# A change to a kernel

A Trainium2 kernel in Tile for eight cores. Each change is traced through the code before it is run; then its result is given, and at the end why.

## The inputs

From the reference program:

~~~python
D_MODEL = 1024
BATCH = 1
SEQ = 256
DEPTH = 2
D_MIX = 2 * D_MODEL
D_SSD = D_MIX // 2
SSD_HEAD_DIM = 64
SSD_HEADS = D_SSD // SSD_HEAD_DIM
SSD_GROUPS = 2
SSD_HEADS_PER_GROUP = SSD_HEADS // SSD_GROUPS
SSD_STATE = 128
SSD_CHUNK = 128
CONV_WIDTH = 4
D_CONV = D_SSD + 2 * SSD_GROUPS * SSD_STATE
D_SGU = D_MIX - D_SSD
SGU_HEAD_DIM = 128
SGU_HEADS = D_SGU // SGU_HEAD_DIM
SGU_CHUNK = 128
D_IN_PROJ = D_SSD + D_CONV + SSD_HEADS + 2 * D_SGU
D_FF = 3584
N_EXPERTS = 8
TOP_K = 2
N_DENSE = (DEPTH + 1) // 2
N_MOE = DEPTH // 2
EPS = 1e-6
kernel_name = 'hymba_style_ssd_gmlp_moe_trunk'
_drawn_inputs = setup_float32
def setup_float32(seed: int = 0) -> dict:
    key = jax.random.key(0)
    ks = jax.random.split(key, 24)
    f32 = jnp.float32
    def nrm(k, shape, scale):
        return jax.random.normal(k, shape, f32) * scale
    def gain(k, shape):
        return 1.0 + 0.02 * jax.random.normal(k, shape, f32)
    dt0 = jnp.exp(jax.random.uniform(ks[5], (DEPTH, SSD_HEADS), f32, np.log(1e-3), np.log(1e-1)))
    dt_bias = dt0 + jnp.log(-jnp.expm1(-dt0))
    a_log = jnp.log(jax.random.uniform(ks[6], (DEPTH, SSD_HEADS), f32, 1.0, 16.0))
    return {
        'x': jax.random.normal(ks[0], (BATCH, SEQ, D_MODEL), f32),
        'norm_mix_g': gain(ks[1], (DEPTH, D_MODEL)),
        'w_in': nrm(ks[2], (DEPTH, D_MODEL, D_IN_PROJ), D_MODEL ** -0.5),
        'conv_w': nrm(ks[3], (DEPTH, CONV_WIDTH, D_CONV), CONV_WIDTH ** -0.5),
        'conv_b': nrm(ks[4], (DEPTH, D_CONV), 0.02),
        'dt_bias': dt_bias,
        'a_log': a_log,
        'd_skip': gain(ks[7], (DEPTH, SSD_HEADS)),
        'ssd_norm_g': gain(ks[8], (DEPTH, D_SSD)),
        'sgu_norm_g': gain(ks[9], (DEPTH, D_SGU)),
        'sgu_norm_b': nrm(ks[10], (DEPTH, D_SGU), 0.02),
        'w_spatial': nrm(ks[11], (DEPTH, SGU_HEADS, SGU_CHUNK, SGU_CHUNK), SGU_CHUNK ** -0.5),
        'b_spatial': gain(ks[12], (DEPTH, SGU_HEADS, SGU_CHUNK)),
        'sgu_out_g': gain(ks[13], (DEPTH, D_SGU)),
        'w_out': nrm(ks[14], (DEPTH, D_MIX, D_MODEL), D_MIX ** -0.5),
        'norm_ffn_g': gain(ks[15], (DEPTH, D_MODEL)),
        'ffn_w_gate': nrm(ks[16], (N_DENSE, D_MODEL, D_FF), D_MODEL ** -0.5),
        'ffn_w_up': nrm(ks[17], (N_DENSE, D_MODEL, D_FF), D_MODEL ** -0.5),
        'ffn_w_down': nrm(ks[18], (N_DENSE, D_FF, D_MODEL), D_FF ** -0.5),
        'moe_w_router': nrm(ks[19], (N_MOE, D_MODEL, N_EXPERTS), D_MODEL ** -0.5),
        'moe_w_gate': nrm(ks[20], (N_MOE, N_EXPERTS, D_MODEL, D_FF), D_MODEL ** -0.5),
        'moe_w_up': nrm(ks[21], (N_MOE, N_EXPERTS, D_MODEL, D_FF), D_MODEL ** -0.5),
        'moe_w_down': nrm(ks[22], (N_MOE, N_EXPERTS, D_FF, D_MODEL), D_FF ** -0.5),
        'final_norm_g': gain(ks[23], (D_MODEL,)),
    }
def setup_float32(seed=0):
    import zlib
    import numpy as np
    out = dict(_drawn_inputs(seed))
    spreads = {}
    factors = {'d_skip': 2.914, 'sgu_norm_g': 4.143, 'sgu_norm_b': 2.927, 'final_norm_g': 2.905}
    for name, (base, spread) in spreads.items():
        noise = np.random.default_rng([zlib.crc32(name.encode()), seed]).standard_normal(out[name].shape)
        drawn = base * np.exp(spread * noise) if base else spread * noise
        out[name] = __import__('jax').numpy.asarray(drawn.astype(out[name].dtype))
    for name, factor in factors.items():
        out[name] = (out[name] * factor).astype(out[name].dtype)
    return out
def setup_inputs():
    return {k: jnp.asarray(v).astype(jnp.bfloat16) for k, v in setup_float32(0).items()}
~~~

## The kernel

This version passes the check below. Parts that the changes do not touch are left out, as marked.

~~~python
from concourse import mybir
import concourse.bass as bass
from concourse.masks import make_identity
AX = ("core_a", "core_b", "hbm")
G = [list(range(8))]
bf = mybir.dt.bfloat16
f32 = mybir.dt.float32
i32 = mybir.dt.int32
ALU = mybir.AluOpType
ACT = mybir.ActivationFunctionType
X = mybir.AxisListType.X
EPS = 1e-6
DEPTH_DMA = 4
def input_shard_spec():
    v = (None, AX)
    return {
        "norm_ffn_g": v, "dt_bias": v, "a_log": v, "d_skip": v, "ssd_norm_g": v,
        "sgu_norm_g": v, "sgu_norm_b": v, "sgu_out_g": v,
        "w_spatial": (None, AX, None, None), "b_spatial": (None, AX, None),
        "ffn_w_gate": (None, None, AX), "ffn_w_up": (None, None, AX), "ffn_w_down": (None, AX, None),
        "moe_w_router": (None, AX, None),
        "moe_w_gate": (None, None, None, AX), "moe_w_up": (None, None, None, AX),
        "moe_w_down": (None, None, AX, None),
        "final_norm_g": (AX,),
    }
def kernel(tc, ins, outs):
    nc = tc.nc
    V, S, PE, PL = nc.vector, nc.scalar, nc.tensor, nc.gpsimd
# ... lines 29 to 34 left out
    ):
# ... lines 36 to 38 left out
        SYNC = mybir.DependencyInfo(mybir.DependencyClass.Sync, mybir.DependencyReason.DATA)
        hist = []
        pend = []
        def wload(o, i):
            pend.append((o, i))
            if not hold[0]:
                flush()
        hold = [False]
        def flush(n=None, after=None):
            n = len(pend) if n is None else n
            while pend and n > 0:
                n -= 1
                d = issue(*pend.pop(0))
                if after is not None:
                    tc.add_manual_dep(d.ins, after.ins.name, SYNC, reason="pace")
                    after = None
        def issue(o, i):
            d = nc.sync.dma_start(out=o, in_=i)
            depth = 8 if len(hist) < 20 else DEPTH_DMA
            if len(hist) >= depth:
                tc.add_manual_dep(d.ins, hist[-depth].ins.name, SYNC, reason="throttle")
            hist.append(d)
            return d
        idb = cp.tile([128, 128], bf, name="idb")
        make_identity(nc, idb[:])
        idf = cp.tile([128, 128], f32, name="idf")
        make_identity(nc, idf[:])
        LT = cp.tile([128, 128], f32, name="LT")
        PL.memset(LT[:], 1.0)
        PL.affine_select(LT[:], LT[:], [[1, 128]], ALU.is_ge, 0.0, base=0, channel_multiplier=-1)
        MN = cp.tile([128, 128], f32, name="MN")
        PL.memset(MN[:], 0.0)
        PL.affine_select(MN[:], MN[:], [[1, 128]], ALU.is_ge, -1e30, base=0, channel_multiplier=-1)
        epsc = cp.tile([128, 1], f32, name="epsc")
        V.memset(epsc[:], EPS)
        dum = cp.tile([128, 1], f32, name="dum")
        ltb = cp.tile([128, 128], bf, name="ltb")
        PL.memset(ltb[:], 1.0)
        PL.affine_select(ltb[:], ltb[:], [[1, 128]], ALU.is_gt, 0.0, base=0, channel_multiplier=-1)
        iota9 = cp.tile([128, 9], f32, name="iota9")
        PL.iota(iota9[:], [[1, 9]], base=0, channel_multiplier=0, allow_small_or_imprecise_dtypes=True)
        iot = cp.tile([128, 512], mybir.dt.float16, name="iot")
        PL.iota(iot[:], [[1, 512]], base=0, channel_multiplier=0, allow_small_or_imprecise_dtypes=True)
        def tabload():
            S.add_instruction(mybir.InstLoadActFuncSet(name=nc.get_next_instruction_name(), ins=[], outs=[], act_func_set_id=6))
        ms = tc.manual_schedule(engines={mybir.EngineType.PE, mybir.EngineType.Activation, mybir.EngineType.DVE, mybir.EngineType.Pool, mybir.EngineType.SP})
        ms.__enter__()
        pz = wk.tile([128, 4, 1040], f32, name="pz")
        def slab(i, n=1040):
            return pz[:, i, 0:n]
        dg = cp.tile([128, 16, 128], bf, name="dg")
        dgf = dg[:].rearrange("p a b -> p (a b)")
        xt = slab(1, 1024).bitcast(bf).rearrange("p (c d) -> p c d", c=2)
        xr = ins["x"][0].rearrange("(c p) d -> p c d", p=128)
        for c in range(2):
            wload(xt[:, c], xr[:, c])
        xs = wk.tile([128, 2, 128], bf, name="xs")
        g0r = cp.tile([16, 128], bf, name="g0r")
        prc = cp.tile([96, 128], bf, name="prc")
        prb = cp.tile([24, 128], bf, name="prb")
        prow = cp.tile([64, 128], bf, name="prow")
        V.memset(prow[:], 0.0)
        S.dma_start(out=g0r[:], in_=ins["norm_mix_g"].rearrange("l (k p) -> (l k) p", p=128))
        S.dma_start(out=prc[:], in_=ins["conv_w"].rearrange("l k (c p) -> (l k c) p", p=128))
        S.dma_start(out=prb[:], in_=ins["conv_b"].rearrange("l (c p) -> (l c) p", p=128))
        tabload()
        ss0 = sm.tile([128, 2], f32, name="ss0")
# ... lines 106 to 108 left out
        bcs = cp.tile([128, 12], bf, name="bcs")
        for i, n in enumerate(("dt_bias", "a_log", "d_skip")):
            PL.dma_start(out=bcs[:, 4 * i:4 * i + 4], in_=ins[n].rearrange("a b -> (a b)").partition_broadcast(128))
        wsr = cp.tile([128, 2, 128], bf, name="wsr")
        S.dma_start(out=wsr[:], in_=ins["w_spatial"].rearrange("l h i j -> i (l h) j"))
        bsB = cp.tile([128, 2, 128], bf, name="bsB")
        S.dma_start(out=bsB[:], in_=ins["b_spatial"].rearrange("l h i -> (l h i)").partition_broadcast(128).rearrange("p (l i) -> p l i", l=2))
        S.dma_start(out=xs[:], in_=xr[:, :, bass.ds(pida * 128, 128)])
        for r, n in ((38, "ssd_norm_g"), (40, "sgu_norm_g"), (42, "sgu_norm_b"), (44, "sgu_out_g"), (46, "norm_ffn_g")):
            PL.dma_start(out=prow[r:r + 2], in_=ins[n][:, :])
        PL.dma_start(out=prow[49:50], in_=ins["final_norm_g"].rearrange("(a b) -> a b", a=1))
        wrt = cp.tile([128, 8], bf, name="wrt")
        PL.dma_start(out=wrt[:], in_=ins["moe_w_router"][0])
        win, winx, wout, gu, guf, dn = [], [], [], [], [], []
        goff = (pid // 4) * 128
        def load_mixer(l):
            w = wp.tile([128, 8, 770], bf, name=f"win{l}", tag="win", bufs=1)
            wi = ins["w_in"][l].rearrange("(k p) f -> p k f", p=128)
            for dst, n, off in ((640, 128, pid * 128 + 3600), (768, 2, pid * 2 + 2560), (512, 128, pid * 128 + 2576), (0, 128, pid * 128 + 1024),
                                (128, 128, goff + 2048), (256, 128, goff + 2304),
                                (384, 128, pid * 128)):
                for kk in ((0, 8),) if n == 2 else ((0, 4), (4, 8)):
                    wload(w[:, kk[0]:kk[1], dst:dst + n], wi[:, kk[0]:kk[1], bass.ds(off, n)])
            win.append(w)
        def load_wout(l):
            w = wp.tile([128, 2, 1024], bf, name=f"wout{l}", tag="wout", bufs=2)
            for i in range(2):
                wload(w[:, i, :], ins["w_out"][l][bass.ds(pid * 128 + 1024 * i, 128), :])
            wout.append(w)
        NG, ND = 5, 4
        gub = [wp.tile([128, 7232], bf, name=f"gub{i}") for i in range(NG)]
        dnb = [wp.tile([128, 4, 1024], bf, name=f"dnb{i}") for i in range(ND)]
        for t in gub:
            V.memset(t[:, 7168:7232], 0.0)
        dnb.append(wp.tile([128, 4, 1024], bf, name="dnb4"))
        for t in dnb:
            V.memset(t[0:64, 3], 0.0)
        pzb = pz[:].rearrange("p a b -> p (a b)").bitcast(bf)
        gub.append(pzb[:, 0:7232])
        gslot = [0, 1, 2, 3, 4, 0, 5, 2, 3]
        actb = [wp.tile([128, 4, 256], bf, name=f"act{i}") for i in range(2)]
        for t in actb:
            V.memset(t[0:64, 3], 0.0)
        GW, TW, UW = (0, 128, 256), 384, (512, 640, 768)
        dslot = [0, 1, 2, 3, 4, 0, 5, 1, 2]
        gsrc = [(ins["ffn_w_gate"][0], ins["ffn_w_up"][0])] + [(ins["moe_w_gate"][0, e], ins["moe_w_up"][0, e]) for e in range(8)]
        dsrc = [ins["ffn_w_down"][0]] + [ins["moe_w_down"][0, e] for e in range(8)]
        def load_gu():
            if len(gu) > 8:
                return
            tf = gub[gslot[len(gu)]]
            t = tf[:, 0:7168].rearrange("p (k f) -> p k f", k=8)
            for h, src in zip((0, 448), gsrc[len(gu)]):
                r = src.rearrange("(k p) f -> p k f", p=128)
                for kk in range(0, 8, 2):
                    wload(t[:, kk:kk + 2, h:h + 448], r[:, kk:kk + 2, :])
            gu.append(t)
            guf.append(tf)
        def load_dn():
            if len(dn) > 8:
                return
            t, d_ = dnb[dslot[len(dn)]], dsrc[len(dn)]
            for k in range(3):
                wload(t[:, k], d_[k * 128 + 64:k * 128 + 192, :])
            wload(t[64:128, 3], d_[0:64, :])
            dn.append(t)
        load_mixer(0)
        load_wout(0)
# ... lines 177 to 179 left out
        oneb = cp.tile([128, 256], bf, name="oneb")
        V.memset(oneb[:], 1.0)
        def rs_act(src, shape, scale, name, pool=None):
            t = (pool or sm).tile(shape, f32, name="rln" + name)
            S.activation(t[:], src, ACT.Ln, scale=scale, bias=epsc[:])
            o = (pool or sm).tile(shape, f32, name="rex" + name)
            S.activation(o[:], t[:], ACT.Exp, scale=-0.5)
            return o
        def table(f):
            if f == ACT.Ln:
                tabload()
            else:
                S.activation(dum[:], epsc[:], f)
        from contextlib import contextmanager
        @contextmanager
        def exchange(*outs):
            with tc.collective(replica_groups=G, shared_outs=[o if isinstance(o, bass.AP) else o[:] for o in outs], sems=len(outs)) as cc:
                left = list(zip(outs, cc.sems))
                def send(src, ag):
                    dst, r = left.pop(0)
                    d_ = dst if isinstance(dst, bass.AP) else dst[:]
                    s_ = src if isinstance(src, bass.AP) else src[:]
                    if ag:
                        cc.remote_dma_broadcast_einops(d_, s_, remote_sem=r, repeat="R p f -> S p R f")
                    else:
                        cc.remote_dma_broadcast_einops(d_, s_, remote_sem=r, rearrange="R p S f -> S p R f")
                    return lambda: cc.wait_inc(r, 16, acquire=[d_])
# ... lines 207 to 209 left out
        misc = mi_cm.__enter__().tile([128, 512], f32, name="misc")
        pp_cm = tc.psum_pool(name="pp", bufs=7)
        pp = pp_cm.__enter__()
        def warm(n):
            for _ in range(n):
                PE.matmul(misc[:, 0:256], lhsT=idb[:], rhs=oneb[:, 0:256], start=True, stop=True)
        def bank(dt=f32, n=512):
            return pp.tile([128, n], dt, name="ps", tag="ps")
        pb = bank(bf, 1024)
        PE.transpose(pb[:, 0:16], g0r[:], idb[0:16, 0:16])
        g0c = cp.tile([128, 16], f32, name="g0c")
        V.tensor_copy(g0c[:], pb[:, 0:16])
        hT = wk.tile([128, 8, 146], f32, name="hT0", tag="hT", bufs=2)[:].rearrange("p a b -> p (a b)")[:, 0:1024].bitcast(bf).rearrange("p (k t) -> p k t", k=8)
# ... lines 223 to 229 left out
        bcf = cp.tile([128, 12], f32, name="bcf")
        pc = cp.tile([128, 64], f32, name="pc")
        pch = cp.tile([128, 64], f32, name="pch")
        dcol = cp.tile([128, 2], f32, name="dcol")
        hres = wk.tile([128, 256], f32, name="hres0", tag="hres", bufs=2)
        wsT = cp.tile([128, 2, 128], bf, name="wsT")
        RR = cp.tile([128, 2, 128], f32, name="R")
        def params0():
            S.activation(bcf[:, 4:8], bcs[:, 4:8], ACT.Exp)
            V.tensor_scalar_mul(bcf[:, 4:8], bcf[:, 4:8], -1.0)
        def params1():
            pb = bank(bf, 1024)
            PE.transpose(pb[:, 0:96], prc[:], idb[0:96, 0:96])
            PE.transpose(pb[:, 96:120], prb[:], idb[0:24, 0:24])
            pcv = cp.tile([128, 10, 12], f32, name="pcv")
            V.tensor_copy(pcv[:].rearrange("p a c -> p (a c)"), pb[:, 0:120])
            for i, o in enumerate((pidv, pidv // 4 + 8, pidv // 4 + 10)):
                V.tensor_copy(pc[:, 8 + 8 * i:16 + 8 * i].unsqueeze(2), pcv[:, 0:8, bass.ds(o, 1)])
                V.tensor_copy(pc[:, 32 + 2 * i:34 + 2 * i].unsqueeze(2), pcv[:, 8:10, bass.ds(o, 1)])
            V.tensor_copy(pc[:, 48:49], g0c[:, bass.ds(pidv + 8, 1)])
        def diags(l):
            for i in range(3):
                for k in range(4):
                    V.tensor_scalar_mul(dg[:, i * 5 + k], idb[:], pc[:, 8 + i * 8 + l * 4 + k:9 + i * 8 + l * 4 + k])
                    yield
                V.tensor_scalar_mul(dg[:, i * 5 + 4], idb[:], pc[:, 32 + 2 * i + l:33 + 2 * i + l])
                yield
            if l == 0:
                dsr = bcf[:, 8:12].rearrange("p (l h) -> p h l", h=2)
                V.tensor_scalar_mul(dcol[0:64], dsr[0:64, 0], 0.5)
                V.tensor_scalar_mul(dcol[64:128], dsr[64:128, 1], 0.5)
            V.tensor_scalar_mul(dg[:, 15], idb[:], dcol[:, l:l + 1])
        def params2():
            pb = bank(bf, 1024)
            PE.transpose(pb[:, 0:64], prow[:], idb[0:64, 0:64])
            V.tensor_copy(pc[:, 38:48], pb[:, 38:48])
            V.tensor_copy(pc[:, 49:50], pb[:, 49:50])
            V.tensor_scalar_mul(pch[:, 38:48], pc[:, 38:48], 0.5)
        def params3():
            px = bank(bf, 1024)
            for c in range(2):
                PE.transpose(px[:, c * 128:c * 128 + 128], xs[:, c], idb[:])
            S.copy(hres[:], px[:, 0:256])
            pw = bank(bf, 1024)
            for l in range(2):
# ... lines 275 to 280 left out
        def gains(l):
            V.tensor_scalar_mul(wout[l][:, 0], wout[l][:, 0], pch[:, 38 + l:39 + l])
            V.tensor_scalar_mul(wout[l][:, 1], wout[l][:, 1], pc[:, 44 + l:45 + l])
        def rows(cols, n, p=None, off=0):
            p = p or bank()
            for j in range(n):
                PE.matmul(p[:, off + j * 128:off + j * 128 + 128], lhsT=cols[:, j:j + 1].to_broadcast([128, 128]), rhs=idf[:], start=True, stop=True)
            return p
        MX = wk.tile([128, 3080], f32, name="MX")
# ... lines 290 to 293 left out
        def temp(shape, dt, name, bufs=1):
            if name not in MXO:
                return wk.tile(shape, dt, name=name, bufs=bufs)
            o, n = MXO[name]
            v = MX[:, o:o + n]
            if dt == bf:
                v = v.bitcast(bf)
            return v if len(shape) == 2 else v.rearrange("p (a b) -> p a b", a=shape[1])
        def mixer(l, hT, ssum, hres):
            w = win[l]
            z0, z1 = [slab(2 + i).rearrange("p (r f) -> p r f", r=8) for i in range(2)]
            vsa = wk.tile([128, 8, 4], f32, name="vsa")
            hTn = wk.tile([128, 1168], f32, name="hTg", tag="hT", bufs=2)[:, 0:1168 if l else 1040].rearrange("p (r f) -> p r f", r=8)
            with exchange(vsa, z0, z1, hTn) as send:
                return mixer_body(l, hT, ssum, hres, w, z0, z1, vsa, hTn, send)
        def mixer_body(l, hT, ssum, hres, w, z0, z1, vsa, hTn, send):
            T = temp
# ... lines 311 to 319 left out
            warm(2)
            rp = rows(rs, 2)
            if l == 0:
                dgs = diags(0)
# ... lines 324 to 326 left out
            def proj(off):
                p = bank()
                for k in range(8):
                    PE.matmul(p[:, 0:256], lhsT=w[:, k, off:off + 128], rhs=hT[:, k, 0:256], start=k == 0, stop=k == 7)
                return p
# ... lines 332 to 334 left out
            ab = sm.tile([128, 4], f32, name="ab")
# ... lines 336 to 352 left out
            S.activation(us[:], us[:], ACT.Gelu)
            table(ACT.Tanh if l == 9 else ACT.Exp)
            xp = T([128, 3, 260], bf, "xp")
            V.memset(xp[:, :, 0:3], 0.0)
# ... lines 357 to 360 left out
            for c in range(2):
                jk = sm.tile([128, 128], f32, name="jk", bufs=1)
# ... lines 363 to 379 left out
            DT = T([128, 4, 128], bf, "DT")
# ... lines 381 to 384 left out
            def ln_stats():
# ... lines 386 to 392 left out
                TT, TS = PL.tensor_tensor, PL.tensor_scalar
# ... lines 394 to 417 left out
            def conv(i):
                p = bank()
                for k in range(4):
                    PE.matmul(p[:, 0:256], lhsT=dg[:, i * 5 + k], rhs=xp[:, i, k:k + 256], start=k == 0, stop=False)
                PE.matmul(p[:, 0:256], lhsT=dg[:, i * 5 + 4], rhs=oneb[:, 0:256], start=False, stop=True)
                th = T([128, 256], f32, "th", 2)
                S.activation(th[:], p[:, 0:256], ACT.Tanh, scale=0.5)
                return p, th
            def convout(i, p, th):
                V.scalar_tensor_tensor(xc[:, i], th[:], 1.0, p[:, 0:256], op0=ALU.add, op1=ALU.mult)
# ... lines 428 to 440 left out
            def zproj(k0):
                for k in range(k0, k0 + 4):
                    PE.matmul(pz[:, 0:256], lhsT=w[:, k, 384:512], rhs=hT[:, k, 0:256], start=k == 0, stop=k == 7)
# ... lines 444 to 455 left out
            else:
                wx = wp.tile([128, 6160], bf, name="wx", tag="win", bufs=1)
                winx.append(wx)
                dnb.append(wx[:, 0:4096].rearrange("p (k d) -> p k d", k=4))
                PL.memset(dnb[5][0:64, 3], 0.0)
                load_dn()
            xdt = T([128, 2, 128], bf, "xdt")
# ... lines 463 to 475 left out
            def scores(c):
                V.scalar_tensor_tensor(sc[:, 2 * c:2 * c + 2], pcb[:, c * 128:c * 128 + 128].unsqueeze(1).to_broadcast([128, 2, 128]), 0.25, DT[:, 2 * c:2 * c + 2], op0=ALU.mult, op1=ALU.mult)
# ... lines 478 to 513 left out
            def sums(i):
                for c in range(2):
                    PE.matmul(pss[i][:, c:c + 1], lhsT=sq[:, i, c * 128:c * 128 + 128], rhs=oneb[:, 0:1], start=True, stop=True)
            def outproj(i, m2):
                p = bank()
                for mm in range(2):
                    m = 2 * m2 + mm
                    PE.matmul(p[:, mm * 256:mm * 256 + 256], lhsT=wout[l][:, i, m * 128:m * 128 + 128], rhs=y[:, i], start=True, stop=True)
                return p
            def evac(i, m2, p):
                dst = pays[i][:, 2 * m2:2 * m2 + 2, 0:128].bitcast(bf)
                src = p[:].rearrange("p (a b) -> p a b", a=2)
                (S.copy if m2 % 2 else V.tensor_copy)(dst, src)
            def sumcols(i):
                V.tensor_scalar_mul(pays[i][:, :, 128:130], pss[i].unsqueeze(1).to_broadcast([128, 8, 2]), 0.25 if i == 0 else 1.0)
            warm(2)
            pw = [outproj(0, 0)]
            sums(0)
            pw += [outproj(0, m2) for m2 in range(1, 4)]
            sumcols(0)
            evac(0, 0, pw[0])
            evac(0, 1, pw[1])
            S.activation(sq[:, 1], y[:, 1], ACT.Square)
            pw.append(outproj(1, 0))
            sums(1)
            evac(0, 2, pw[2])
            evac(0, 3, pw[3])
            wz[0] = send(pays[0], False)
            pw += [outproj(1, m2) for m2 in range(1, 4)]
            sumcols(1)
            for m2 in range(4):
                evac(1, m2, pw[4 + m2])
            wz[1] = send(pays[1], False)
            table(ACT.Ln)
            hn = wk.tile([128, 256], f32, name="hn", tag="hres", bufs=2)
            prs, ps_ = [], []
            warm(13)
            for i in range(2):
                z = zz[i]
                wz[i]()
                st_ = sm.tile([128, 2], f32, name="st_")
                d = V.tensor_reduce(st_[:], z[:, :, 128:130].rearrange("p r s -> p s r"), axis=X, op=ALU.add)
                rz = rs_act(st_[:], [128, 2], 1.0 / 1024, f"z{i}")
                if l == 0 and i == 0:
                    flush(9, d)
                if l == 1 and i == 1:
                    flush(4, d)
                p, pr = bank(), bank()
                for r in range(8):
                    PE.matmul(p[:, 0:256], lhsT=idb[:], rhs=z[:, r, 0:128].bitcast(bf), start=r == 0, stop=r == 7)
                    if r == 5 and i == 1:
                        rows(rz, 2, pr)
                if i == 0:
                    rows(rz, 2, pr)
                ps_.append(p)
                prs.append(pr)
                warm(2 if i == 0 else 12)
            r0 = T([128, 256], f32, "rBy0")
            r1 = T([128, 256], f32, "rBy1")
            tt = T([128, 256], f32, "tt")
            V.tensor_copy(r0[:], prs[0][:, 0:256])
            V.tensor_mul(tt[:], ps_[0][:, 0:256], r0[:])
            S.copy(r1[:], prs[1][:, 0:256])
            V.tensor_add(hn[:], tt[:], hres[:])
            tt = T([128, 256], f32, "tt")
# ... lines 579 to 583 left out
        def tok_consts():
            wrg = cp.tile([128, 8], f32, name="wrg")
            V.tensor_scalar_mul(wrg[:], wrt[:], pc[:, 47:48])
            RF = cp.tile([128, 136], f32, name="RF")
# ... lines 588 to 593 left out
            gB = cp.tile([128, 2, 128], f32, name="gBr")
            V.tensor_copy(gB[:].rearrange("p a b -> p (a b)"), gffr[:, 0:256])
            return RF, gB
        def share_tok(hn, hTf, send):
            h3t = wk.tile([128, 2, 136], f32, name="h3t")
            pay = wk.tile([128, 292], bf, name="pay3")
            stt = pay[:, 256:292].bitcast(f32).rearrange("p (c s) -> p c s", c=2)
            for c in range(2):
                p = bank()
                PE.matmul(p[:, 0:136], lhsT=hn[:, c * 128:c * 128 + 128], rhs=RF[:], start=True, stop=True)
                d = S.copy(h3t[:, c], p[:, 0:136])
            for c in range(2):
                jk = sm.tile([128, 128], f32, name="jk", bufs=1)
                S.activation(jk[:], h3t[:, c, 0:128], ACT.Square, accum_out=stt[:, c, 8:9])
                V.tensor_mul(pay[:, c * 128:c * 128 + 128], h3t[:, c, 0:128], gB[:, 0])
                V.tensor_copy(stt[:, c, 0:8], h3t[:, c, 128:136])
            PL.memset(gub[5][:, 7168:7232], 0.0)
            load_gu()
            flush(None, d)
# ... lines 613 to 616 left out
        def share(hn, gcol, hTf, send, idle):
            pay = wk.tile([128, 130], f32, name="pay", bufs=2)
            V.tensor_scalar_mul(pay[:, 0:128].bitcast(bf), hn[:], gcol)
            sq = wk.tile([128, 256], bf, name="hsq")
            S.activation(sq[:], hn[:], ACT.Square)
            ps = misc[:, 272:274]
            for c in range(2):
                PE.matmul(ps[:, c:c + 1], lhsT=sq[:, c * 128:c * 128 + 128], rhs=oneb[:, 0:1], start=True, stop=True)
            d = V.tensor_copy(pay[:, 128:130], ps[:, 0:2])
            flush(22, d)
            wait = send(pay, True)
            idle()
            warm(18)
            wait()
            ss = sm.tile([128, 2], f32, name="hss")
            V.tensor_reduce(ss[:], hTf[:, :, 128:130].rearrange("p r s -> p s r"), axis=X, op=ALU.add)
            return hTf.bitcast(bf), ss[:]
        def ffn_up(g, hT, rB, act, rs):
            def window(c0):
                p = bank()
                for k in range(8):
                    PE.matmul(p[:, 0:256], lhsT=g[:, k, c0:c0 + 128], rhs=hT[:, k, 0:256], start=k == 0, stop=k == 7)
                return p
            sl = MX[:, 0:1024].rearrange("p (a b) -> p a b", a=4)
            def silu(p, hi, lo):
                gs = wk.tile([128, 256], f32, name="gs", tag="th", bufs=2)
                n = 128 if lo is not None else 64
                V.tensor_mul(gs[0:n], p[0:n, 0:256], rB[0:n])
                S.activation(sl[64:128, hi], gs[0:64], ACT.Silu)
                if lo is not None:
                    S.activation(sl[0:64, lo], gs[64:128], ACT.Silu)
            def out(m, p):
                q = slice(64 if m == 3 else 0, 128)
                V.tensor_mul(sl[q, m], sl[q, m], rB[q])
                V.tensor_mul(act[q, m], p[q, 0:256], sl[q, m])
            p0 = window(GW[0])
            rp = rows(rs, 2)
            V.tensor_copy(rB[:], rp[:, 0:256])
            pt = window(TW)
            silu(p0, 3, 0)
            p1 = window(GW[1])
            silu(pt, 2, None)
            u0 = window(UW[0])
            out(3, pt)
            silu(p1, 0, 1)
            p2 = window(GW[2])
            out(0, u0)
            u1 = window(UW[1])
            silu(p2, 1, 2)
            u2 = window(UW[2])
            out(1, u1)
            out(2, u2)
        hres, hT, ss = mixer(0, hT, ss0[:], hres)
        z = slab(2, 1024).bitcast(bf).rearrange("p (r t) -> p r t", r=8)
        hTn = wk.tile([128, 1168], f32, name="hTg", tag="hT", bufs=2)[:, 0:1040].rearrange("p (r f) -> p r f", r=8)
        ex = exchange(z, hTn)
        send = ex.__enter__()
        rs = rs_act(ss, [128, 2], 1.0 / 1024, "c")
        table(ACT.Silu)
        rB = wk.tile([128, 256], f32, name="rBf", tag="rB", bufs=1)
        act = actb[0]
        ffn_up(gu[0], hT, rB, act, rs)
        table(ACT.Ln)
        part = slab(0, 1024).bitcast(bf).rearrange("p (r t) -> p r t", r=8)
        pd = [bank() for _ in range(4)]
        for n, ks in enumerate(((3,), (0, 1), (2,))):
            for m in range(8):
                for k in ks:
                    PE.matmul(pd[m // 2][:, (m % 2) * 256:(m % 2) * 256 + 256], lhsT=dn[0][:, k, m * 128:m * 128 + 128], rhs=act[:, k],
                              start=n == 0 and m % 2 == 0, stop=n == 2 and m % 2 == 1, skip_group_check=True)
        warm(26)
        for m2 in range(4):
            dst = part[:, 2 * m2:2 * m2 + 2].rearrange("p a b -> p (a b)")
            if m2 % 2:
                S.copy(dst, pd[m2][:])
            else:
                V.tensor_copy(dst, pd[m2][:])
        load_gu()
        load_dn()
        send(part, False)()
        p = bank()
        for r in range(8):
            d = PE.matmul(p[:, 0:256], lhsT=idb[:], rhs=z[:, r], start=r == 0, stop=r == 7)
            if r == 0:
                flush(4, d)
        hn = wk.tile([128, 256], f32, name="hn", tag="hres", bufs=2)
        d = V.tensor_add(hn[:], p[:, 0:256], hres[:])
        warm(9)
        hres = hn
        consts = []
        def idle():
            gains(1)
            consts.extend(tok_consts())
        hT, ss = share(hres, pc[:, 48:49], hTn, send, idle)
        RF, gB = consts
        ex.__exit__(None, None, None)
        hres, hTf, (h3t, gB) = mixer(1, hT, ss, hres)
        hk = hTf.bitcast(bf)
        pp_cm.__exit__(None, None, None)
        mi_cm.__exit__(None, None, None)
        pp_cm = tc.psum_pool(name="pm", bufs=1)
        pm = pp_cm.__enter__()
        M8 = [pm.tile([128, 512], f32, name=f"m{i}") for i in range(8)]
        lg = wk.tile([128, 2, 9], f32, name="lg")
        V.tensor_reduce(lg[:].rearrange("p c s -> p (c s)"), hk[:, :, 256:292].bitcast(f32).rearrange("p r s -> p s r"), axis=X, op=ALU.add)
        mx = wk.tile([128, 2, 8], f32, name="mx")
        mi = wk.tile([128, 2, 8], mybir.dt.uint32, name="mi")
        for c in range(2):
            V.max(mx[:, c], lg[:, c, 0:8])
            V.max_index(mi[:, c], mx[:, c], lg[:, c, 0:8])
        mif = wk.tile([128, 2, 2], f32, name="mif")
        V.tensor_copy(mif[:], mi[:, :, 0:2])
        io = iota9[:].unsqueeze(1).unsqueeze(1).to_broadcast([128, 2, 2, 9])
        mb_ = mif[:].unsqueeze(3).to_broadcast([128, 2, 2, 9])
        OH = wk.tile([128, 2, 2, 9], bf, name="OH")
        GT = wk.tile([128, 2, 2, 9], bf, name="GT")
        V.tensor_tensor(OH[:], io, mb_, op=ALU.is_equal)
        V.tensor_tensor(GT[:], io, mb_, op=ALU.is_gt)
        rs = rs_act(lg[:, :, 8], [128, 2], 1.0 / 1024, "c")
        pos = M8[7]
        for c in range(3):
            o = pos[:, c * 9:c * 9 + 9]
            seq = [(oneb[:, 0:128], GT[:, a, b]) for a in range(2) for b in range(2)]
            if c < 2:
                seq += [(ltb[:], OH[:, c, b]) for b in range(2)]
            if c == 1:
                seq += [(oneb[:, 0:128], OH[:, 0, b]) for b in range(2)]
            for q, (a, b) in enumerate(seq):
                PE.matmul(o, lhsT=a, rhs=b, start=q == 0, stop=q == len(seq) - 1)
        htn = wk.tile([128, 8, 146], f32, name="htn", tag="hT", bufs=2)[:].rearrange("p a b -> p (a b)")[:, 0:1024].bitcast(bf).rearrange("p (c k t) -> p c k t", c=2, k=8)
        V.tensor_scalar_mul(htn[:, 0], hk[:, :, 0:128], rs[:, 0:1])
        S.activation(htn[:, 1], hk[:, :, 128:256], ACT.Copy, scale=rs[:, 1:2])
        table(ACT.Silu)
        offf = wk.tile([128, 9], f32, name="offf")
        V.tensor_copy(offf[:], pos[:, 18:27])
        offi = wk.tile([128, 9], i32, name="offi")
        V.tensor_copy(offi[:], pos[:, 18:27])
        ncf = wk.tile([128, 8], f32, name="ncf")
        V.tensor_sub(ncf[:], offf[:, 1:9], offf[:, 0:8])
        nci = wk.tile([128, 8], i32, name="nci")
        V.tensor_scalar_max(nci[:], ncf[:], 1.0)
        pr_ = wk.tile([128, 2, 2, 9], f32, name="pr_")
        V.tensor_tensor(pr_[:], OH[:], pos[:, 0:18].rearrange("p (c e) -> p c e", c=2).unsqueeze(2).to_broadcast([128, 2, 2, 9]), op=ALU.mult)
        sl4 = wk.tile([128, 2, 2], f32, name="sl4")
        V.tensor_reduce(sl4[:], pr_[:], axis=X, op=ALU.add)
        nregs = {}
        aregs = {}
        def count(e):
            nv = nc.values_load(nci[0:1, e:e + 1], engines=[mybir.EngineType.PE], min_val=1, max_val=256)
            nregs[e] = PE.shape_register(e)
            PE.move_shape([nregs[e]], [[(1, nv)]])
            nv = nc.values_load(nci[0:1, e:e + 1], engines=[mybir.EngineType.Activation], min_val=1, max_val=256)
            aregs[e] = S.shape_register(e)
            S.move_shape([aregs[e]], [[(1, nv), (256, 2)]])
        def offset(e, eng):
            return nc.values_load(offi[0:1, e:e + 1], engines=[eng], min_val=0, max_val=512)
        for _ in range(8):
            PE.matmul(M8[6][:], lhsT=idb[:], rhs=iot[:].bitcast(bf), start=True, stop=True)
        count(0)
        wx = winx[0]
        OB = wx[:, 4096:5120].rearrange("p (c s) -> p c s", c=2)
        o2 = wx[:, 5120:6144].rearrange("p (c s) -> p c s", c=2)
        for c in range(2):
            V.tensor_scalar(o2[:, c], iot[:], sl4[:, c, 1:2], None, op0=ALU.is_equal)
            V.tensor_scalar(OB[:, c], iot[:], sl4[:, c, 0:1], None, op0=ALU.is_equal)
            V.tensor_add(OB[:, c], OB[:, c], o2[:, c])
        XT = MX[:, 0:3072].bitcast(bf).rearrange("p (k t) -> p k t", k=8)
        PL.memset(XT[:, :, 512:768], 0.0)
        for c, k in [(0, k) for k in range(4)] + [(1, k) for k in range(4)] + [(c, k) for k in range(4, 8) for c in range(2)]:
            PE.matmul(M8[k][:], lhsT=htn[:, c, k], rhs=OB[:, c], start=c == 0, stop=c == 1)
        for k in range(8):
            if k % 2:
                S.copy(XT[:, k, 0:512], M8[k][:])
            else:
                V.tensor_copy(XT[:, k, 0:512], M8[k][:])
        dl = wk.tile([128, 2], f32, name="dl")
        PL.tensor_tensor(dl[:], mx[:, :, 0], mx[:, :, 1], op=ALU.subtract)
        PL.tensor_tensor(dl[:], dl[:], rs[:], op=ALU.mult)
        w2 = wk.tile([128, 2, 2], f32, name="w2")
        GS = dgf[:, 0:1024].rearrange("p (b t) -> p b t", b=4)
        def gate_weights():
            for j in range(2):
                S.activation(w2[:, :, j], dl[:], ACT.Tanh, scale=0.5 if j == 0 else -0.5)
            PL.tensor_scalar(w2[:], w2[:], 0.5, 0.5, op0=ALU.mult, op1=ALU.add)
            for c in range(2):
                PL.tensor_scalar(OB[:, c], iot[:], sl4[:, c, 0:1], w2[:, c, 0:1], op0=ALU.is_equal, op1=ALU.mult)
                PL.tensor_scalar(o2[:, c], iot[:], sl4[:, c, 1:2], w2[:, c, 1:2], op0=ALU.is_equal, op1=ALU.mult)
                PL.tensor_tensor(OB[:, c], OB[:, c], o2[:, c], op=ALU.add)
        def gate_matrix():
            for b in range(4):
                for c in range(2):
                    PE.matmul(M8[6 + b // 2][:, (b % 2) * 256 + c * 128:(b % 2) * 256 + c * 128 + 128], lhsT=OB[:, c, b * 128:b * 128 + 128], rhs=idb[:], start=True, stop=True)
            for h in range(2):
                S.copy(GS[:, 2 * h:2 * h + 2].rearrange("p b t -> p (b t)"), M8[6 + h][:])
        zo = gub[1][:, 0:6144].rearrange("p (m s) -> p m s", m=8)
        xes = {}
        def slots(e):
            if e == 0:
                xes[e] = XT[:, :, 0:256]
                return
            xe = wp.tile([128, 2, 1024], bf, name="xe", tag="wout", bufs=2)[:].rearrange("p a (b c) -> p (a b) c", b=4)
            V.tensor_copy(xe, XT[:, :, bass.ds(offset(e, mybir.EngineType.DVE), 256)])
            xes[e] = xe
        slots(0)
        acts = {}
        done = [tc.alloc_semaphore("doneA"), tc.alloc_semaphore("doneV")]
        copies = []
        def gateup(e):
            g, xe = guf[1 + e], xes[e]
            act = acts[e] = actb[e % 2]
            r, ra = nregs[e], aregs[e]
            sl = pzb[:, 7232:8256].rearrange("p (s t) -> p s t", s=4)
            def window(c0, i):
                o = M8[i // 2][:, i % 2 * 256:i % 2 * 256 + 256].shape_from_register(r)
                for k in range(8):
                    PE.matmul(o, lhsT=g[:, k * 896 + c0:k * 896 + c0 + 128], rhs=xe[:, k].shape_from_register(r), start=k == 0, stop=k == 7)
            def pair(q, i):
                return sl[q, i:i + 2].rearrange("p s t -> p (s t)").shape_from_register(ra)
            lo, hi = slice(0, 64), slice(64, 128)
            if e < 7:
                slots(e + 1)
            window(GW[0], 0)
            window(GW[1], 1)
            S.activation(pair(hi, 0), M8[0][lo].shape_from_register(ra), ACT.Silu)
            S.activation(pair(lo, 1), M8[0][hi].shape_from_register(ra), ACT.Silu)
            window(GW[2], 2)
            window(TW, 3)
            S.activation(pair(hi, 2), M8[1][lo].shape_from_register(ra), ACT.Silu)
            S.activation(sl[lo, 3], M8[1][hi, 0:256], ACT.Silu)
            V.tensor_mul(act[hi, 3], M8[1][hi, 256:512], sl[hi, 0])
            window(UW[0], 4)
            window(UW[1], 5)
            for a, b in ((0, 2),) if e < 7 else ((0, 1), (1, 2)):
                V.tensor_mul(act[:, a:b].rearrange("p a b -> p (a b)"), M8[2][:, 256 * a:256 * b], sl[:, 1 + a:1 + b].rearrange("p a b -> p (a b)"))
            window(UW[2], 6)
            V.tensor_mul(act[:, 2], M8[3][:, 0:256], sl[:, 3])
            if e in (6, 7):
                drained()
            if e < 7:
                count(e + 1)
        def drained():
            for j, t in enumerate((S, V)):
                t.drain().then_inc(done[j], 1)
        def down(e):
            d, act, b0 = dn[1 + e], acts[e], 4 if e < 7 else 0
            ks = ((0, 1), (2, 3)) if e < 7 else ((3,), (0,), (1,), (2,))
            for n in ks:
                for m in range(8):
                    for k in n:
                        PE.matmul(M8[b0 + m // 2][:, (m % 2) * 256:(m % 2) * 256 + 256].shape_from_register(nregs[e]), lhsT=d[:, k, m * 128:m * 128 + 128],
                                  rhs=act[:, k].shape_from_register(nregs[e]), start=k == ks[0][0] and m % 2 == 0, stop=k == ks[-1][-1] and m % 2 == 1, skip_group_check=True)
            offs = [offset(e, t) if e else 0 for t in (mybir.EngineType.DVE, mybir.EngineType.Activation)]
            sact = (1, 1, 0, 1) if e < 7 else (1, 0, 1, 1)
            for m2 in range(4):
                dst = zo[:, 2 * m2:2 * m2 + 2, bass.ds(offs[sact[m2]], 256)] if e else zo[:, 2 * m2:2 * m2 + 2, 0:256]
                src = M8[b0 + m2][:].rearrange("p (a b) -> p a b", a=2)
                if e == 7 and m2 == 3:
                    copies.extend([S.copy(zo[:, 6, bass.ds(offs[1], 256)], src[:, 0]), V.tensor_copy(zo[:, 7, bass.ds(offs[0], 256)], src[:, 1])])
                else:
                    copies.append(S.copy(dst, src) if sact[m2] else V.tensor_copy(dst, src))
            if e > 5:
                drained()
        gateup(0)
        gate_weights()
        for e in range(8):
            if e < 7:
                gateup(e + 1)
                load_gu()
            if e == 4:
                gate_matrix()
            if e == 2:
                lt = wk.tile([128, 2, 8], f32, name="lt")
                for i in range(2):
                    PL.tensor_scalar(lt[:, i], offf[:, 0:8], 256.0 + 128 * i, None, op0=ALU.is_lt)
                for n in (4, 2, 1):
                    PL.tensor_tensor(lt[:, :, 0:n], lt[:, :, 0:n], lt[:, :, n:2 * n], op=ALU.add)
                PL.tensor_scalar(lt[:, :, 0], lt[:, :, 0], 5.0, -4.0, op0=ALU.max, op1=ALU.add)
                ni = wk.tile([128, 2], i32, name="ni")
                PL.tensor_copy(ni[:], lt[:, :, 0])
                need = [nc.values_load(ni[0:1, i:i + 1], engines=[mybir.EngineType.Pool], min_val=1, max_val=4) for i in range(2)]
            down(e)
            load_dn()
        pieces = ((0, 2), (2, 3), (3, 4))
        zr = [gub[4][:, 1024 * a:1024 * b].rearrange("p (r t) -> p r t", r=8) for a, b in pieces]
        fin = wk.tile([128, 1168], f32, name="fin", tag="hT", bufs=2)[:, 0:1040].rearrange("p (r f) -> p r f", r=8)
        ex = exchange(*zr, fin)
        send = ex.__enter__()
        wait_z = []
        for i, (a, b) in enumerate(pieces):
            if i < 2:
                for j in range(2):
                    PL.wait_ge(done[j], need[i])
            wait_z.append(send(zo[:, :, 128 * a:128 * b], False))
            if i < 2:
                for c in copies:
                    tc.declare_no_dep(send.cc.last_trigger.ins, c.ins, reason="done[] counts the experts that the piece needs")
        tabload()
        py = M8[4:7] + M8[0:1]
        yb = dgf[:, 1024:1536]
        def warm8(n):
            for _ in range(n):
                PE.matmul(M8[7][:], lhsT=idb[:], rhs=iot[:].bitcast(bf), start=True, stop=True)
        for i, (a, b) in enumerate(pieces):
            wait_z[i]()
            for m in range(a, b):
                for r in range(8):
                    PE.matmul(py[m][:, 0:128], lhsT=zr[i][:, r, (m - a) * 128:(m - a) * 128 + 128], rhs=idb[:], start=r == 0, stop=r == 7)
            for m in range(a, b):
                V.tensor_copy(yb[:, m * 128:m * 128 + 128], py[m][:, 0:128])
            if i < 2:
                warm8((0, 3)[i])
        pay = wk.tile([128, 2, 130], bf, name="pay4")
        h4 = wk.tile([128, 2, 128], f32, name="h4")
        ph = M8[1:3]
        for b in range(4):
            for c in range(2):
                PE.matmul(ph[c][:, 0:128], lhsT=GS[:, b, c * 128:c * 128 + 128], rhs=yb[:, b * 128:b * 128 + 128], start=b == 0, stop=b == 3)
        for c in range(2):
            V.tensor_add(h4[:, c], ph[c][:, 0:128], h3t[:, c, 0:128])
            jk = sm.tile([128, 128], f32, name="jk", bufs=1)
            S.activation(jk[:], h4[:, c], ACT.Square, accum_out=pay[:, c, 128:130].bitcast(f32))
        for c in range(2):
            V.tensor_mul(pay[:, c, 0:128], h4[:, c], gB[:, 1])
        send(pay[:].bitcast(f32).rearrange("p c f -> p (c f)"), True)()
        ex.__exit__(None, None, None)
        f4 = fin.bitcast(bf).rearrange("p r (c f) -> p r c f", c=2)
        ss = sm.tile([128, 2], f32, name="hss")
        for c in range(2):
            V.tensor_reduce(ss[:, c:c + 1], f4[:, :, c, 128:130].bitcast(f32).rearrange("p r s -> p (r s)"), axis=X, op=ALU.add)
        rs = rs_act(ss[:], [128, 2], 1.0 / 1024, "c")
        o = wk.tile([128, 8, 146], f32, name="o", tag="hT", bufs=2)[:].rearrange("p a b -> p (a b)")[:, 0:1024].bitcast(bf).rearrange("p (c t) -> p c t", c=2)
        V.tensor_scalar_mul(o[:, 0].rearrange("p (r f) -> p r f", r=8), f4[:, :, 0, 0:128], rs[:, 0:1])
        S.activation(o[:, 1, 512:1024].rearrange("p (r f) -> p r f", r=4), f4[:, 4:8, 1, 0:128], ACT.Copy, scale=rs[:, 1:2])
        V.tensor_scalar_mul(o[:, 1, 0:512].rearrange("p (r f) -> p r f", r=4), f4[:, 0:4, 1, 0:128], rs[:, 1:2])
        nc.sync.dma_start(out=out[0, 0:128, :], in_=o[:, 0])
        S.dma_start(out=out[0, 128:256, 512:1024], in_=o[:, 1, 512:1024])
        nc.sync.dma_start(out=out[0, 128:256, 0:512], in_=o[:, 1, 0:512])
        ms.__exit__(None, None, None)
        pp_cm.__exit__(None, None, None)
~~~

## The check

Each version is built for the chip and then run in the instruction-level simulator with its race detector on. The run must end, and the outputs must be finite and agree with the reference within bounds. A version can fail by a data race, a semaphore race, a deadlock, NaN or inf, wrong values, a read of memory that it has not written, or a refusal by the build. The simulator fills memory that was never written with NaN and refuses most reads of bytes that still belong to an earlier tile. Tile gives a tile its slot at its first write; tiles of one tag take their slots in the order in which the code first writes them, while other ready work may be reordered; a deadlock over slots is found when the kernel is built.

## Change 1, to the kernel above

~~~diff
--- before.py
+++ after.py
@@ -820,7 +820,7 @@
         slots(0)
         acts = {}
         done = [tc.alloc_semaphore("doneA"), tc.alloc_semaphore("doneV")]
-        copies = []
+        copies = [], []
         def gateup(e):
             g, xe = guf[1 + e], xes[e]
             act = acts[e] = actb[e % 2]
@@ -866,14 +866,13 @@
                         PE.matmul(M8[b0 + m // 2][:, (m % 2) * 256:(m % 2) * 256 + 256].shape_from_register(nregs[e]), lhsT=d[:, k, m * 128:m * 128 + 128],
                                   rhs=act[:, k].shape_from_register(nregs[e]), start=k == ks[0][0] and m % 2 == 0, stop=k == ks[-1][-1] and m % 2 == 1, skip_group_check=True)
             offs = [offset(e, t) if e else 0 for t in (mybir.EngineType.DVE, mybir.EngineType.Activation)]
-            sact = (1, 1, 0, 1) if e < 7 else (1, 0, 1, 1)
-            for m2 in range(4):
-                dst = zo[:, 2 * m2:2 * m2 + 2, bass.ds(offs[sact[m2]], 256)] if e else zo[:, 2 * m2:2 * m2 + 2, 0:256]
-                src = M8[b0 + m2][:].rearrange("p (a b) -> p a b", a=2)
-                if e == 7 and m2 == 3:
-                    copies.extend([S.copy(zo[:, 6, bass.ds(offs[1], 256)], src[:, 0]), V.tensor_copy(zo[:, 7, bass.ds(offs[0], 256)], src[:, 1])])
-                else:
-                    copies.append(S.copy(dst, src) if sact[m2] else V.tensor_copy(dst, src))
+            for eng, m0, m1 in ((1, 0, 2), (1, 2, 4), (0, 4, 6), (1, 6, 7), (0, 7, 8)):
+                dst = zo[:, m0:m1, bass.ds(offs[eng], 256)] if e else zo[:, m0:m1, 0:256]
+                src = M8[b0 + m0 // 2][:].rearrange("p (a b) -> p a b", a=2)[:, m0 % 2:m0 % 2 + m1 - m0]
+                c = S.copy(dst, src) if eng else V.tensor_copy(dst, src)
+                for p in copies[1 - eng]:
+                    tc.declare_no_dep(c.ins, p.ins, reason="each engine writes rows of its own")
+                copies[eng].append(c)
             if e > 5:
                 drained()
         gateup(0)
@@ -903,12 +902,11 @@
         send = ex.__enter__()
         wait_z = []
         for i, (a, b) in enumerate(pieces):
-            if i < 2:
-                for j in range(2):
-                    PL.wait_ge(done[j], need[i])
+            for j in range(2):
+                PL.wait_ge(done[j], need[i] if i < 2 else 4)
             wait_z.append(send(zo[:, :, 128 * a:128 * b], False))
             if i < 2:
-                for c in copies:
+                for c in copies[0] + copies[1]:
                     tc.declare_no_dep(send.cc.last_trigger.ins, c.ins, reason="done[] counts the experts that the piece needs")
         tabload()
         py = M8[4:7] + M8[0:1]
~~~

### Trace

1. The diff, hunk by hunk.
 - Hunk 1: `copies` changes from one list to a pair of lists, index 0 for DVE and 1 for ACT.
 - Hunk 2: in `down(e)`, the four evacuations by `m2` become five: (ACT, rows 0-1), (ACT, 2-3), (DVE, 4-5), (ACT, 6), (DVE, 7). It touches `zo` (`gub[1]`), banks `M8[b0]` to `M8[b0+3]` and the offset registers. Each new copy also gets `tc.declare_no_dep(c.ins, p.ins, ...)` against every earlier copy of the other engine.
 - Hunk 3: piece 2 also waits on `done[0]` and `done[1]`, with value 4. The loop over `copies` now joins the two lists.

2. Python and shapes. `copies = [], []` makes a tuple of two lists, and both are only appended to. `offs` is built in the order DVE, Activation, so `offs[0]` is a DVE register and `offs[1]` an ACT register. With `eng` 1 the copy is `S.copy` with `offs[1]`; with 0 it is `V.tensor_copy` with `offs[0]`. For (1, 6, 7), `src` is `M8[b0+3]` viewed [128, 2, 256] and sliced `0:1`; `dst` is `zo[:, 6:7, ...]`, [128, 1, 256]. For (0, 7, 8) the slice is `1:2`. The shapes agree. Both engines may read PSUM, and the output goes to bf16 SBUF, so each operand is legal.

3. Do the rows of `zo` still come out right where experts overlap? Each expert writes 256 columns from its offset, and expert e+1 must overwrite the surplus of expert e. Rows 0-3 and 6 are written by ACT for every e; rows 4, 5 and 7 by DVE for every e. The declared pairs are always of opposite engines, so no pair that writes one row is released. The Trainium skill states strict FIFO for ScalarE and VectorE, and Tile still tracks the same-engine pairs. The old code moved rows 2-3 to DVE and 4-5 to ACT at e = 7; the new one does not, so no cross-engine overwrite is left. As far as the SBUF writes go, the declared reason "each engine writes rows of its own" holds.

4. Is the first write to `zo` safe against expert 0's weights in `gub[1]`? `gslot[1]` is 1, so `gateup(0)` reads `gub[1]` on PE. The copies of `down(0)` read banks that the matmuls of `down(0)` write, which follow `gateup(0)` on PE, and the skill has matmuls complete in program order. The released pairs contain no PE instruction, so this order stays.

5. The semaphores. `drained()` runs in `gateup(6)`, `gateup(7)`, `down(6)` (`e > 5`) and `down(7)`. In loop order these are trips 5, 6, 6 and 7, giving values 1, 2, 3, 4 on each of `doneA` and `doneV`. Piece 2's `wait_ge(done[j], 4)` is met by the fourth drain of each engine, after `down(7)`'s copies. `need` is bounded by `min_val=1, max_val=4`, so the values that Pool waits for never pass 4. Each semaphore has one incrementing engine, and nothing in the printed lines clears it. Could it hang? ACT and DVE run `down(7)` without needing anything from Pool after the sends, so the fourth increment arrives.

6. Do pieces 0 and 1 still cover their data? They drop the edges to all copies and rely on `done`. With `need` 1 the first drain follows the copies of `down(0)` to `down(4)`; value 2 follows `down(5)`, 3 follows `down(6)`, 4 follows `down(7)`. Those positions hold on both engines, since each expert's copies are issued before the next drain on either queue. Piece 2 has the explicit wait for 4 in addition to Tile's own edges. The sends are ordered.

7. What else does each released pair share besides `zo`? The banks read are:
 - ACT rows 0-1: `M8[b0]`.
 - ACT rows 2-3: `M8[b0+1]`.
 - DVE rows 4-5: `M8[b0+2]`.
 - ACT row 6: `M8[b0+3]`, columns 0-255.
 - DVE row 7: `M8[b0+3]`, columns 256-511.
 The last two are on different engines, in the same bank, over all 128 partitions. For e = 0 to 6 that is bank tile `M8[7]`; for e = 7 it is `M8[3]`.

8. Is there anything that orders those two reads? On PE both wait for the same group: `stop` is set at `m % 2 == 1`, so m = 7 closes it. That gives both a common predecessor, not an order. Tile would serialize a same-bank pair of two engines within one tile. But when the DVE copy of row 7 is made, `copies[1]` already holds the ACT copy of row 6, so the loop `for p in copies[1 - eng]` executes `declare_no_dep` on exactly this pair. The declaration names two instructions, not a tensor, so its printed form does not spare the `M8` edge.

9. Is there a path through other instructions? On ACT the sequence is rows 0-1, 2-3, 6; on DVE it is 4-5, 7. No DVE instruction between the ACT row 6 copy and the DVE row 7 copy waits on ACT: the DVE 4-5 copy precedes in code and is itself released from the ACT copies. The drains come after both. No path is found.

10. Can they meet in time? Using the skill's PSUM-to-SBUF costs, ACT takes (172+512)/1.2 = 570 ns per pair of rows and DVE (120+512)/0.96 = 658 ns. Suppose the banks close at 0, 130, 260 and 390 ns. ACT runs 0-570, 570-1140, then row 6 from 1140 to about 1497. DVE runs 260-918, then row 7 from 918 to about 1310. They overlap for some 170 ns. With closes at 240 ns spacing, DVE row 7 starts at about 1138, nearly together with ACT. The overlap recurs for several experts.

11. Does a pair of reads count? The Trainium skill's PSUM page says that two engines on the same bank and quadrant at once raise a collision, ScalarE read with VectorE read included and disjoint columns included, and that readers mostly get wrong data. The earlier code had one such split, at e = 7 and `m2 == 3`, but made no declaration between those copies, so Tile's bank ordering applied there. That case does not clear the new pair.

12. Other effects on the banks. `down(e+1)` writes `M8[4:8]` again and must wait for both readers of `M8[7]`; those PE-to-copy edges are not declared away. The same holds for `py`, which uses `M8[4:7]` and `M8[0]`, for `ph` on `M8[1:3]`, and for `warm8` on `M8[7]`. No pool, tag or space changes.

13. Weighing. Rows of `zo`, offsets, shapes and the `done` counts all close. The one fault that remains is the unordered pair of reads of `M8[b0+3]` by ACT (row 6) and DVE (row 7), first met at `down(0)` on `M8[7]`. It stems from a reason that covers only the written rows. What leaves room for a pass is that the declaration might leave a bank edge in place, or that read against read is not reported; the printed lines settle neither. The forecast is a PSUM bank conflict.

Verdict before the run: it fails with a data race (chance of passing: 34 in 100).

### Result

The version failed with a data race.

~~~text
concourse.bass_interp.WorkerRaceCondition: Worker process crashed during simulation: 1 (exit code 1), 2 (exit code 1), 3 (exit code 1), 4 (exit code 1), 5 (exit code 1), 6 (exit code 1), 7 (exit code 1), 8 (exit code 1)
Worker 1 raised bass_rust.PsumBankConflict: PSUM bank conflict (core 0): DVE READ(m7_1455) and the earlier Activation READ(m7_1455) both use PSUM bank 7, partitions 0-31, and nothing orders them: the earlier instruction is Activation instruction #113 and engine DVE is only synchronized with Activation instructions through #110. Two engines may not access one 2048-byte PSUM bank within the same 32-partition quadrant at the same time, reads included and whether or not their bytes overlap (here partitions 0-127 on Activation and 0-127 on DVE): the bank is one single-ported RAM per partition and t [cut]
Prior Instruction I-1843 : ACT TensorCopy wait:S[PE_88]>=763 out=[dt.bfloat16@gub1_177_set+4608:[[7232, 128], [1, 256]]] in=[dt.float32@m7_1455_set:[[512, 128], [1, 256]]]  update:S[Activation_88]++1 layer=timed_kernel
Current Instruction I-1844 : DVE TensorCopy wait:S[PE_88]>=763 out=[dt.bfloat16@gub1_177_set+5376:[[7232, 128], [1, 256]]] in=[dt.float32@m7_1455_set+256:[[512, 128], [1, 256]]]  update:S[DVE_88]++1 layer=timed_kernel
Prior Instruction Traceback:
File "kernel.py", line 896, in kernel
down(e)
File "kernel.py", line 872, in down
c = S.copy(dst, src) if eng else V.tensor_copy(dst, src)
~~~

## Trying a fix

Step 8 found it: ACT I-1843 (#113; DVE knows ACT through #110) and DVE I-1844 read m7; 4608 = 6*768 and 5376 = 7*768 are rows 6 and 7 at e = 0. Row 7's declaration must spare that ACT copy, `copies[1][-1]`; this also mends M8[3] at e = 7.

~~~diff
--- before.py
+++ after.py
@@ -871,5 +871,5 @@
                 src = M8[b0 + m0 // 2][:].rearrange("p (a b) -> p a b", a=2)[:, m0 % 2:m0 % 2 + m1 - m0]
                 c = S.copy(dst, src) if eng else V.tensor_copy(dst, src)
-                for p in copies[1 - eng]:
+                for p in copies[1 - eng][:-1] if m0 == 7 else copies[1 - eng]:
                     tc.declare_no_dep(c.ins, p.ins, reason="each engine writes rows of its own")
                 copies[eng].append(c)
~~~

The ACT row 6 copy is the last entry of copies[1] when row 7 is declared, so Tile's bank edge returns for every expert. Readers of M8[7] from different experts stay ordered through the PE writes between them. No semaphore, count or tile changes, and the new edge runs forward only. The remaining risk is that the other released pairs hide an edge that later accesses of zo relied on; the waits on done cover the sends. Chance of passing: 82 in 100.

The patched version passed the check.

The run confirms that keeping the one edge between rows 6 and 7 is enough for this check; the patched version was not run on a chip. The patch cures the fault and leaves the other declarations of the change in place. The DVE copy of row 7 now waits for the ACT copy of row 6 and so, since ScalarE runs its queue in order, also for the ACT copies of rows 0 to 3 before it. Its declarations against earlier ACT copies therefore no longer release anything. The exemption could also test for a shared bank instead of `m0 == 7`.

## Why change 1 failed

The rule, given by the message and by the Trainium skill's PSUM page, is that two engines may not use one bank and 32-partition quadrant at the same time, reads and disjoint bytes included. Before the change `down` emptied each bank with one engine up to expert 6, and the split at e = 7 kept Tile's bank order. A chip would be harmed if the reads overlap: the page records wrong data mostly returned on trn2.

The trace in hindsight. The forecast was right. Steps 7 and 8 decided it.

Step 12 overstates one thing: `down(e+1)` writes `M8[4:8]` again only up to expert 6, since `down(7)` has `b0 = 0` and writes `M8[0:4]`.

The timings in step 10 rest on assumed bank-close times and show only that an overlap is plausible.

The first result settles both doubts of step 13: the declaration left no bank edge in place, and two reads are reported. The `done` counts of step 5 recount to 1, 2, 3 and 4; the patched version leaves those waits alone and passes.

To carry over. When a dependency between two instructions is declared away because their outputs are disjoint, check their inputs as well: two engines reading different columns of one PSUM bank in the same 32-partition quadrant still need an order.
